# A change to a kernel

A Trainium2 kernel in Tile. Each change is traced through the code before it is run; then its result is given, and at the end why.

## The inputs

From the reference program:

~~~python
D_MODEL = 2048
BATCH = 1
SEQ = 512
DEPTH = 1
HEAD_DIM = 128
D_MIX = D_MODEL
FOX_HEADS = 8
NSA_HEADS = 8
NSA_KV_HEADS = 2
NSA_GROUP = NSA_HEADS // NSA_KV_HEADS
CMP_LEN = 32
CMP_STRIDE = 16
CMP_HIDDEN = 2 * HEAD_DIM
SLC_LEN = 64
SLC_TOPK = 16
WINDOW = 512
Q_BLOCK = 128
D_FF = ((8 * D_MODEL // 3 + 255) // 256) * 256
ROPE_THETA = 10000.0
NORM_EPS = 1e-6
MASK_VALUE = -1e30
SEL_BONUS = 1e6
D_IN = (3 * FOX_HEADS * HEAD_DIM + FOX_HEADS + NSA_HEADS * HEAD_DIM
        + 6 * NSA_KV_HEADS * HEAD_DIM + 3 * NSA_HEADS)
kernel_name = "hymba_fox_nsa_adaln_block"
_drawn_inputs = setup_inputs
def setup_inputs(seed: int = 0) -> dict:
    key = jax.random.key(seed)
    ks = jax.random.split(key, 24)
    f32 = jnp.float32
    nrm = lambda k, shape, s: jax.random.normal(k, shape, f32) * s
    L = DEPTH
    x = jax.random.normal(ks[0], (BATCH, SEQ, D_MODEL), f32)
    c = jax.random.normal(ks[1], (BATCH, D_MODEL), f32)
    offset = jax.random.randint(ks[2], (BATCH, 1), 0, 1024, dtype=jnp.int32)
    positions = offset + jnp.arange(SEQ, dtype=jnp.int32)[None, :]
    return {
        "x": x,
        "c": c,
        "positions": positions,
        "w_ada": nrm(ks[3], (L, D_MODEL, 6 * D_MODEL), 0.5 * D_MODEL ** -0.5),
        "b_ada": nrm(ks[4], (L, 6 * D_MODEL), 0.02),
        "norm_attn": 1.0 + nrm(ks[5], (L, D_MODEL), 0.02),
        "norm_ffn": 1.0 + nrm(ks[6], (L, D_MODEL), 0.02),
        "w_in": nrm(ks[7], (L, D_MODEL, D_IN), D_MODEL ** -0.5),
        "b_fgate": 2.0 + nrm(ks[8], (L, FOX_HEADS), 0.5),
        "cmp_pos": nrm(ks[9], (L, CMP_LEN, HEAD_DIM), 0.02),
        "w_kc1": nrm(ks[10], (L, CMP_LEN * HEAD_DIM, CMP_HIDDEN), (CMP_LEN * HEAD_DIM) ** -0.5),
        "w_kc2": nrm(ks[11], (L, CMP_HIDDEN, HEAD_DIM), CMP_HIDDEN ** -0.5),
        "w_vc1": nrm(ks[12], (L, CMP_LEN * HEAD_DIM, CMP_HIDDEN), (CMP_LEN * HEAD_DIM) ** -0.5),
        "w_vc2": nrm(ks[13], (L, CMP_HIDDEN, HEAD_DIM), CMP_HIDDEN ** -0.5),
        "beta_fox": 1.0 + nrm(ks[14], (L, FOX_HEADS * HEAD_DIM), 0.02),
        "beta_nsa": 1.0 + nrm(ks[15], (L, NSA_HEADS * HEAD_DIM), 0.02),
        "w_out": nrm(ks[16], (L, D_MIX, D_MODEL), D_MIX ** -0.5),
        "w_gate": nrm(ks[17], (L, D_MODEL, D_FF), D_MODEL ** -0.5),
        "w_up": nrm(ks[18], (L, D_MODEL, D_FF), D_MODEL ** -0.5),
        "w_down": nrm(ks[19], (L, D_FF, D_MODEL), D_FF ** -0.5),
        "final_norm": 1.0 + nrm(ks[20], (D_MODEL,), 0.02),
    }
def setup_inputs(seed=0):
    import zlib
    import numpy as np
    out = dict(_drawn_inputs(seed))
    spreads = {}
    factors = {'norm_attn': 8.0,
     'norm_ffn': 8.0,
     'cmp_pos': 8.0,
     'beta_fox': 8.0,
     'beta_nsa': 8.0,
     'final_norm': 2.878}
    for name, (base, spread) in spreads.items():
        noise = np.random.default_rng([zlib.crc32(name.encode()), seed]).standard_normal(out[name].shape)
        drawn = base * np.exp(spread * noise) if base else spread * noise
        out[name] = __import__('jax').numpy.asarray(drawn.astype(out[name].dtype))
    for name, factor in factors.items():
        out[name] = (out[name] * factor).astype(out[name].dtype)
    return out
~~~

## The kernel

This version passes the check below. Parts that the changes do not touch are left out, as marked.

~~~python
from contextlib import ExitStack
import numpy as np
import concourse.bass as bass
import concourse.tile as tile
from concourse import mybir
from concourse._compat import with_exitstack
F32 = mybir.dt.float32
F32R = mybir.dt.float32r
I32 = mybir.dt.int32
AF = mybir.ActivationFunctionType
OP = mybir.AluOpType
AX = mybir.AxisListType
P = 128
T = 512
NT = T // P
D = 2048
ND = D // P
DFF = 5632
HD = 128
FH = 8
NH = 8
EPS = 1e-6
# ... lines 23 to 29 stand in the diff
NCMP = 31
C_QF, C_KF, C_VF, C_FL = 0, 1024, 2048, 3072
C_QN, C_KC, C_VC = 3080, 4104, 4360
C_KS, C_VS, C_KW, C_VW, C_GN = 4616, 4872, 5128, 5384, 5640
D_IN = 5664
MAGIC = 12582912.0
TWO_PI = 6.283185307179586
PI_C = 3.1415925
GC = 0.7978845608028654
K_ID, K_FRQ, K_NEG, K_ONE = 0, 128, 129, 257
K_TRI, K_CM, K_CN = 258, 770, 898
K_ALL = 1026
def _constants():
    c = np.zeros((P, K_ALL), np.float32)
    i = np.arange(P)
    c[:, K_ID:K_ID + P] = np.eye(P, dtype=np.float32)
    c[:, K_ONE] = 1.0
# ... lines 47 to 52 left out
    q = np.arange(NT)[None, :, None] * P + i[:, None, None]
# ... lines 54 to 58 left out
def _pi_parts():
    out, rest = [], TWO_PI
    for _ in range(3):
        e = 2.0 ** (np.floor(np.log2(rest)) - 7)
        v = np.floor(rest / e) * e
        out.append(float(v))
        rest -= v
    out.append(float(np.float32(rest)))
    return out
@with_exitstack
def hymba_block(ctx: ExitStack, tc: tile.TileContext, x, c, positions, w_ada, b_ada, norm_attn,
# ... lines 70 to 73 left out
    w_ada, w_in, w_out = w_ada[0], w_in[0], w_out[0]
    w_gate, w_up, w_down = w_gate[0], w_up[0], w_down[0]
    w_kc1, w_kc2, w_vc1, w_vc2 = w_kc1[0], w_kc2[0], w_vc1[0], w_vc2[0]
    def pool(stack, name, bufs=1, **kw):
        return stack.enter_context(tc.tile_pool(name=name, bufs=bufs, **kw))
    con = pool(ctx, "con")
    aw = ExitStack()
    act = pool(aw, "act")
    wts = pool(aw, "wts")
# ... lines 83 to 86 left out
    def uid(s):
        n_uid[0] += 1
        return f"{s}_{n_uid[0]}"
    SETS = {"mm": 4, "s": 3, "o": 1}
    BANKS_A = ["mm"] * 4
    BANKS_B = ["s", "s", "s", "o"]
    ctx.enter_context(tc.manual_schedule(engines={mybir.EngineType.SP}))
    def bank(tag, shape=(P, T)):
        return ps.tile(list(shape), F32, tag=tag, name=uid("ps" + tag), bufs=SETS[tag])
    def split_ap(t):
        return t.bitcast(F32)
    cs = con.tile([P, K_TRI], F32, name="cs")
    nc.sync.dma_start(cs, cst[:, 0:K_TRI])
    ident = cs[:, K_ID:K_ID + P]
    one_col = cs[:, K_ONE:K_ONE + 1]
    md = ExitStack()
    mid = pool(md, "mid")
    st = ExitStack()
    early = pool(st, "early")
    st.enter_context(tc.manual_schedule())
    crow = early.tile([ND, P], F32, name="crow")
# ... lines 108 to 117 stand in the diff
    nc.gpsimd.dma_start(rows1[112:128], norm_ffn.rearrange("o (r p) -> (o r) p", p=P))
    rows2 = early.tile([64, P], F32, name="rows2")
    nc.gpsimd.dma_start(rows2[0:8], beta_fox.rearrange("o (r p) -> (o r) p", p=P))
    nc.gpsimd.dma_start(rows2[8:16], beta_nsa.rearrange("o (r p) -> (o r) p", p=P))
    nc.gpsimd.dma_start(rows2[16:32], final_norm.rearrange("(r p) -> r p", p=P))
    nc.gpsimd.dma_start(rows2[32:64], cmp_pos[0])
    posi = early.tile([P, T], I32, name="posi")
    nc.gpsimd.dma_start(posi, positions.to_broadcast([P, T]))
    bfg = con.tile([P, FH], F32, name="bfg")
    nc.gpsimd.dma_start(bfg, b_fgate.to_broadcast([P, FH]))
    sl = con.tile([P, ND], F32, name="sl")
    se = con.tile([P, ND], F32, name="se")
    b = bank("o")
    nc.tensor.transpose(b[:, 0:ND], crow, ident[0:ND, 0:ND])
    crow = b[:, 0:ND]
    nc.scalar.activation(se, crow, AF.Exp, scale=-1.0)
    nc.vector.tensor_scalar(se, se, 1.0, None, op0=OP.add)
    nc.vector.reciprocal(se, se)
    nc.vector.tensor_tensor(sl, crow, se, op=OP.mult)
    def rstd_of(ssum, n, name):
        v = con.tile([P, NT], F32, name=name)
        r = con.tile([P, NT], F32, name=name + "r")
        s = con.tile([P, NT], F32, name=name + "s")
        nc.vector.tensor_scalar(v, ssum, 1.0 / n, EPS, op0=OP.mult, op1=OP.add)
        nc.scalar.activation(s, v, AF.Sqrt)
        nc.vector.tensor_scalar(v, v, -0.5, None, op0=OP.mult)
        nc.vector.reciprocal(r, s)
        nc.vector.tensor_tensor(s, r, r, op=OP.mult)
        nc.vector.tensor_tensor(s, s, v, op=OP.mult)
        nc.vector.scalar_tensor_tensor(r, s, 1.5, r, op0=OP.add, op1=OP.mult)
        return r
    def rows_of(r, tag, s):
        b = bank(tag)
        for t in range(NT):
            nc.tensor.matmul(b[:, t * P:(t + 1) * P], r[:, t:t + 1].to_broadcast([P, P]), ident,
# ... lines 153 to 178 stand in the diff
    nc.vector.tensor_copy(vec[:, 0:P], b[:, 0:P])
    b = bank("s")
    nc.tensor.transpose(b[:, 0:64], rows2, ident[0:64, 0:64])
    nc.vector.tensor_copy(vec[:, P:], b[:, 0:64])
    b_mod = vec[:, 0:96]
    n_attn, n_ffn = vec[:, 96:112], vec[:, 112:128]
# ... lines 185 to 191 stand in the diff
        return fetch_w(parts, ct, nk, extra, src, width, bufs)()
    def fetch_w(parts, ct, nk=2, extra=None, src=None, width=T, bufs=3):
        pl = src or wts
        wr = pl.tile([P, nk, width], F32, tag="wr", name=uid("wr"), bufs=bufs)
        w = 0
        for part, n in parts:
            nc.sync.dma_start(wr[:, :, w:w + n], part(ct * nk * P, nk))
            w += n
        held = []
        def high():
            n_split[0] += 1
            if spare and n_split[0] % 3 == 0:
                both = spare[0].tile([P, 2, nk, width], F32R, tag="wx", name=uid("wx"), bufs=1)
                wh, wl = both[:, 0], both[:, 1]
            else:
                wh = pl.tile([P, nk, width], F32R, tag="wh", name=uid("wh"), bufs=2)
                wl = pl.tile([P, nk, width], F32R, tag="wl", name=uid("wl"), bufs=2)
            todo = [(slice(0, w), wr[:, :, 0:w])]
            if extra is not None:
                e = extra[:, ct * nk:(ct + 1) * nk, :]
                todo.append((slice(w, w + e.shape[2]), e))
            held.extend((wh, wl, todo))
            for sc, v in todo:
                nc.scalar.copy(wh[:, :, sc], v)
# ... lines 216 to 220 left out
        def halves():
# ... lines 222 to 227 left out
        def high_now():
            early_high.append(1)
            high()
        halves.high = high_now
        return halves
    def cols(wd, c0, n):
        def f(r0, nk):
            return wd[r0:r0 + nk * P, c0:c0 + n].rearrange("(k p) n -> p k n", p=P)
        return (f, n)
    def cols2(wd, c0, step, cnt, n):
        return [cols(wd, c0 + i * step, n) for i in range(cnt)]
    def mm_ws(dst, wh, wl, k, w0, ah, al, first, last):
        w = slice(w0, w0 + P)
        nc.tensor.matmul(dst, wh[:, k, w], ah, start=first, stop=False)
        nc.tensor.matmul(dst, wh[:, k, w], al, start=False, stop=False)
        nc.tensor.matmul(dst, wl[:, k, w], ah, start=False, stop=last)
    def mm_as(dst, wh, wl, ah, al, first, last, **kw):
        nc.tensor.matmul(dst, ah, wh, start=first, stop=False, **kw)
        nc.tensor.matmul(dst, al, wh, start=False, stop=False, **kw)
        nc.tensor.matmul(dst, ah, wl, start=False, stop=last, **kw)
    def gemm(parts, a, nchunk, outs, extra=None, order=None, n_ada=0, n_cmp=0, n_att=0, k0=0, k1=None,
             hook=None, start=0, first=()):
        order = list(range(nchunk)) if order is None else order
        for ct in range(k0 // 2, (nchunk if k1 is None else k1) // 2):
            i = ct - k0 // 2
            wh, wl = first[i]() if i < len(first) else load_w(parts, order[2 * ct] // 2, extra=extra)
# ... lines 254 to 262 left out
            if hook is not None:
# ... lines 264 to 267 left out
    def bank_pieces(out):
        kind, w0, n, b = out
        def ws(wh, wl, k, ahl, first, last):
            mm_ws(b, wh, wl, k, w0, *ahl, first, last)
        def tok(t):
            ts = slice(t * P, (t + 1) * P)
            def f(wh, wl, k, ahl, first, last):
                ah, al = ahl[0][:, ts], ahl[1][:, ts]
                if kind == "as":
                    mm_as(b[t][:, 0:n], wh[:, k, w0:w0 + n], wl[:, k, w0:w0 + n], ah, al, first, last)
                else:
                    pick = [v[:, k, 0:3 * P].rearrange("p (a b) -> p a b", b=P)[:, 0::2, :]
                            if kind == "as02" else v[:, k, w0:w0 + n] for v in (wh, wl)]
                    mm_as(b[t // 2][:, t % 2, :], pick[0], pick[1], ah, al,
                          first and t % 2 == 0, last, skip_group_check=True)
            return f
        return [ws] if kind == "ws" else [tok(t) for t in range(NT)]
    class Attention:
        def __init__(self):
            self.queue, self.wait, self.pv, self.credit = [], [], None, 0.0
        def step(self):
            if self.pv is not None:
                self.pv()
                self.pv = None
            if len(self.wait) >= LAG or (self.wait and not self.queue):
                it = self.wait.pop(0)
                it[1]()
                self.pv = it[2]
            if self.queue:
                it = self.queue.pop(0)
                it[0]()
                self.wait.append(it)
        def busy(self):
            return bool(self.queue or self.wait or self.pv)
        def run(self, n):
            self.credit += n
            while self.credit >= 1:
                self.credit -= 1
                if self.busy():
                    self.step()
        def drain(self):
            while self.busy():
                self.step()
    att = Attention()
    side_ada, side_cmp = [], []
    def pump(side, n):
        while n and side:
# ... lines 315 to 317 left out
            except StopIteration:
                side.pop(0)
    def ada_block(pl, sec, j, width=512, nj=2):
        acc = pl.tile([P, width], F32, tag="acc", name=uid("acc"), bufs=1)
        c0 = sec * D + j * width
        src = w_ada[:, c0:c0 + width].rearrange("(q p) n -> p q n", p=P)
        n = width // P
        for q0 in range(0, ND, nj):
            wr = wts.tile([P, nj, width], F32, tag="wr", name=uid("ad"), bufs=3)
            nc.sync.dma_start(wr, src[:, q0:q0 + nj, :])
            for q in range(nj):
                s = sl[:, q0 + q:q0 + q + 1]
                if q0 + q == 0:
                    nc.vector.tensor_scalar(acc, wr[:, q, :], s, None, op0=OP.mult)
                else:
                    nc.vector.scalar_tensor_tensor(acc, wr[:, q, :], s, acc, op0=OP.mult, op1=OP.add)
            yield
        b = bank("s")
        for i in range(n):
            nc.tensor.matmul(b[:, i:i + 1], acc[:, i * P:(i + 1) * P], one_col, start=True, stop=True,
                             skip_group_check=True)
        m0 = sec * ND + j * n
        nc.vector.tensor_tensor(mod[:, m0:m0 + n], b[:, 0:n], b_mod[:, m0:m0 + n], op=OP.add)
    a_vec = con.tile([P, 2, ND], F32, name="a_vec")
    def scale_vec(which, i0, n):
        s0 = (1 if which == 0 else 4) * ND + i0
        nv = n_attn if which == 0 else n_ffn
        nc.vector.scalar_tensor_tensor(a_vec[:, which, i0:i0 + n], mod[:, s0:s0 + n], 1.0,
                                       nv[:, i0:i0 + n], op0=OP.add, op1=OP.mult)
    def act_tile(name, i):
        h = act.tile([P, T], F32R, tag="ah", name=uid(name + "h"), bufs=ND)
# ... lines 349 to 362 stand in the diff
        nc.vector.tensor_tensor(l, t, split_ap(h), op=OP.subtract)
        u.append((h, l))
    cosT = sinT = None
    def tables():
        nonlocal cosT, sinT
        cosT = mid.tile([P, T], F32, tag="cos", name="cosT")
        sinT = mid.tile([P, T], F32, tag="sin", name="sinT")
        ang = posi.bitcast(F32)
        nc.scalar.copy(ang, posi)
# ... lines 372 to 378 stand in the diff
            yield
            nc.vector.tensor_scalar(kk, kk, MAGIC, None, op0=OP.subtract)
            yield
            cur = ang
            for pc in _pi_parts():
                nc.vector.scalar_tensor_tensor(dst, kk, -pc, cur, op0=OP.mult, op1=OP.add)
                cur = dst
                yield
            if turn:
                nc.vector.tensor_scalar(dst, dst, TWO_PI / 4, None, op0=OP.add)
                yield
            nc.vector.tensor_scalar(dst, dst, PI_C, -PI_C, op0=OP.min, op1=OP.max)
            yield
        for dst in (sinT, cosT):
            nc.scalar.activation(dst, dst, AF.Sin)
    S0 = [bank(t) for t in BANKS_B]
    S1 = [bank("mm") for _ in range(3)]
# ... lines 396 to 399 left out
    NJ = ND // 2
    HJ = NJ // 2
    def w_pairs(j):
        s1 = fetch_w(p_s1, j, src=early, width=3 * P, bufs=2)
        if j < HJ:
            return [fetch_w(p_qn, j), s1]
        i = 2 * (j - HJ)
# ... lines 407 to 409 left out
    def units(w, pr, outs, n):
        return [unit(w, k, 2 * pr + k, n, m, outs) for k in range(2) for m in range(len(outs))]
    def keep_half():
        nonlocal part
        part = mid.tile([P, 4, T], F32, tag="wx", name="part")
        for m in range(4):
            if m % 2:
                nc.vector.tensor_copy(part[:, m, :], S0[m])
            else:
                nc.scalar.copy(part[:, m, :], S0[m])
        S0[:] = [bank(t) for t in BANKS_B]
    xsp = dram.tile([ND, P, T], F32, name="xsp")
    SLOTS = 8 * NJ
    def due(step, what):
        for n in range(7, SLOTS, 8):
            if step == n + (LAGS0 if n == 7 else LAGS)[what]:
# ... lines 426 to 446 stand in the diff
        if i < 3 and 1 <= j - (r < 7) < NJ and i < len(fetched[j - (r < 7)]):
            fetched[j - (r < 7)][i].high()
        if j == 1 and r < 2:
            fetched[0][r].high()
        i = AT.get(r, 3) if j < NJ else AT_END.get(r, 3)
        if 1 < j <= NJ and i < len(fetched[j - 1]):
            w = fetched[j - 1][i]()
            halves.setdefault(j - 1, []).append(w)
            pr = 2 * (j - 1 - HJ) + i // 2
# ... lines 456 to 497 stand in the diff
            for k2, sec in ((0, 1), (1, 0)):
                m0 = sec * ND + 2 * jj
                nc.vector.tensor_tensor(mod[:, m0:m0 + 2], sums[jj][:, 2 * k2:2 * k2 + 2], b_mod[:, m0:m0 + 2],
                                        op=OP.add)
            scale_vec(0, jj * 2, 2)
            pend = [modulate(i) for i in (2 * jj, 2 * jj + 1)]
            if jj == 0:
                halves[0] = [fetched[0][0]()]
        n = due(step, 2)
        if n is not None:
            for p in pend:
                modulate_low(*p)
            jj = n // 8
            if jj == 0:
                halves[0].append(fetched[0][1]())
            if jj < HJ:
                todo += units(halves[jj][0], jj, S0, ND // 2) + units(halves[jj][1], jj, S1, ND)
            if jj == HJ - 1:
                todo.append(keep_half)
        n = due(step, 3 if step < SLOTS else 2)
        if n is not None and n // 8 >= HJ:
            todo += units(halves[n // 8][1], n // 8, S1, ND)
# ... lines 520 to 534 stand in the diff
    pb = pool(at, "pb")
    ca = pa.tile([P, K_ALL - K_CM], F32, name="ca")
    cmask, cneg = ca[:, 0:P], ca[:, P:]
    def sc_tile(name):
        return pa.tile([P, T], F32, tag="sc", name=uid(name), bufs=5)
    def pair(tag, bufs, name, shape=(P, T)):
        return (pa.tile(list(shape), F32R, tag=tag + "h", name=uid(name + "h"), bufs=bufs),
                pa.tile(list(shape), F32R, tag=tag + "l", name=uid(name + "l"), bufs=bufs))
    def roped(src, dst, scale, ct, snt, n):
        sw = sc_tile("sw")[:, 0:n]
        r = sc_tile("r")[:, 0:n]
        nc.scalar.activation(sw[0:64], src[64:128], AF.Copy, scale=scale)
        nc.scalar.activation(sw[64:128], src[0:64], AF.Copy, scale=scale)
        nc.vector.scalar_tensor_tensor(r, src, scale, ct, op0=OP.mult, op1=OP.mult)
        nc.gpsimd.tensor_tensor(sw, sw, snt, op=OP.mult)
        nc.gpsimd.tensor_tensor(r, r, sw, op=OP.add)
        h, l = dst
        nc.scalar.copy(h, r)
        nc.vector.tensor_tensor(l, r, split_ap(h), op=OP.subtract)
    def evac_pair(src, dst, scale=None):
        h, l = dst
        if scale is None:
            nc.scalar.copy(h, src)
            nc.vector.tensor_tensor(l, src, split_ap(h), op=OP.subtract)
        else:
            nc.scalar.activation(h, src, AF.Copy, scale=scale)
            nc.vector.scalar_tensor_tensor(l, src, scale, split_ap(h), op0=OP.mult, op1=OP.subtract)
# ... lines 562 to 566 left out
    def v_tiles():
        return (pb.tile([P, NT, 256], F32R, tag="vh", name=uid("vh"), bufs=2),
                pb.tile([P, NT, 256], F32R, tag="vl", name=uid("vl"), bufs=2))
    def v_banks():
        return [bank("mm", (P, 2, 256)) for _ in range(2)]
# ... lines 572 to 582 left out
    def compress(which, w1, w2d):
        hb = bank("s", (P, 256))
        for s in range(2):
            if s == 0:
                both = mid.tile([P, 2, 16, 64], F32R, tag="wx", name=uid("cA"))
                A = both[:, 0], both[:, 1]
            else:
                A = [pb.tile([P, 3 * NT + 1, P], F32R, tag="pt" + c, name=uid("cA"), bufs=1)
                     .rearrange("p a b -> p (a b)")[:, 0:1024].rearrange("p (l b) -> p l b", b=64) for c in "hl"]
            for g in range(2):
                raw = q_tmp("cr").rearrange("p (l b) -> p l b", b=32)
                nc.vector.tensor_tensor(
                    raw, S0[2 * which + g].rearrange("p (b l) -> p l b", l=16),
                    posT[:, 16 * s:16 * s + 16].unsqueeze(2).to_broadcast([P, 16, 32]), op=OP.add)
# ... lines 597 to 616 left out
        nc.scalar.copy(g1, hb[0:63])
        nc.vector.tensor_tensor(g2, g1, g1, op=OP.mult)
        nc.vector.tensor_scalar(g2, g2, 0.044715 * GC, GC, op0=OP.mult, op1=OP.add)
        nc.vector.tensor_tensor(g2, g2, g1, op=OP.mult)
        nc.scalar.activation(g2, g2, AF.Tanh)
        nc.vector.tensor_scalar(g2, g2, 1.0, 0.5, op0=OP.add, op1=OP.mult)
        nc.vector.tensor_tensor(g2, g1, g2, op=OP.mult)
        yield
        b = bank("s", (P, 2, 64))
        for m in range(2):
            nc.tensor.transpose(b[:, m, 0:63], g2[:, m * P:(m + 1) * P], ident[0:63, 0:63])
            nc.vector.tensor_copy(ht[:, m, :, 0:NCMP], b[:, m].rearrange("p (g b) -> p g b", b=32)[:, :, 0:NCMP])
        yield
        if which == 0:
            b = bank("s", (P, 2, 32))
# ... lines 632 to 636 left out
            nc.scalar.copy(sw[0:64], b[64:128])
            nc.scalar.copy(sw[64:128], b[0:64])
            for g in range(2):
                nc.vector.tensor_tensor(kr[:, g, 0:NCMP], b[:, g, 0:NCMP], cosT[:, 31::16], op=OP.mult)
                nc.vector.tensor_tensor(sw[:, g, 0:NCMP], sw[:, g, 0:NCMP], sinT[:, 31::16], op=OP.mult)
                nc.vector.tensor_tensor(kr[:, g, 0:NCMP], kr[:, g, 0:NCMP], sw[:, g, 0:NCMP], op=OP.add)
            nc.scalar.copy(kch, kr)
            nc.vector.tensor_tensor(kcl, kr, split_ap(kch), op=OP.subtract)
        else:
            for g in range(2):
                b = bank("s", (P, P))
                for m in range(2):
                    hr = pa.tile([P, 4, 32], F32, tag="hr", name=uid("hr"), bufs=1)
                    nc.vector.tensor_copy(hr, ht[:, m, g:g + 1, :].to_broadcast([P, 4, 32]))
# ... lines 651 to 654 left out
    def z_qn(g, nxt, **kw):
        Z = [bank("mm") for _ in range(4)]
        gemm([cols(w_in, C_QN + 512 * g, 512)], u, ND, [("ws", i * P, P, Z[i]) for i in range(4)], **kw)
        w = nxt()
        if g == 0:
            for i in range(4):
                nc.vector.tensor_tensor(part[:, i, :], part[:, i, :], Z[i], op=OP.add)
# ... lines 662 to 669 left out
    w_v0 = z_qn(0, lambda: ahead(p_v0, extra=wsm), k0=ND // 2, start=ND // 2, first=z_first)
    nc.sync.dma_start(ca, cst[:, K_CM:])
    side_cmp.append(compress(0, w_kc1, w_kc2))
    side_cmp.append(compress(1, w_vc1, w_vc2))
    bks = [bank("mm", (P, 288)) for _ in range(NT)]
    gemm(p_v0, u, ND, [("as", 0, 288, bks)], extra=wsm, n_cmp=7, first=w_v0)
# ... lines 676 to 679 left out
    zsm = pa.tile([P, NT, 32], F32, name="zsm")
    vn = {0: v_tiles()}
    for t in range(NT):
        nc.scalar.copy(zsm[:, t, :], bks[t][:, 256:288])
        evac_pair(bks[t][:, 0:256], (vn[0][0][:, t, :], vn[0][1][:, t, :]))
    lf = pa.tile([P, NT, 8], F32, name="lf")
    la = pa.tile([P, NT, 8], F32, name="la")
    lb = pa.tile([P, NT, 8], F32, name="lb")
    nc.vector.tensor_tensor(lf, zsm[:, :, 0:8], bfg[:, None, :].to_broadcast([P, NT, 8]), op=OP.add)
    nc.scalar.activation(la, lf, AF.Abs)
    nc.scalar.activation(la, la, AF.Exp, scale=-1.0)
    nc.scalar.activation(la, la, AF.Ln, bias=1.0)
    nc.vector.tensor_scalar(lb, lf, 0.0, None, op0=OP.min)
    nc.vector.tensor_tensor(lf, lb, la, op=OP.subtract)
    gate = pa.tile([P, NT, 24], F32, name="gate")
    nc.scalar.activation(gate, zsm[:, :, 8:32], AF.Exp, scale=-1.0)
    nc.vector.tensor_scalar(gate, gate, 1.0, None, op0=OP.add)
    nc.vector.reciprocal(gate, gate)
    b = bank("s")
    for t in range(NT):
        nc.tensor.matmul(b[0:8, t * P:], lf[:, t, :], tri[:, 0:T - t * P],
                         start=t == 0, stop=t == NT - 1)
    cumd = dram.tile([8, 4, T], F32, name="cumd")
    cum = [pa.tile([8, T], F32R, tag="sc", name=f"cum{i}", bufs=5) for i in range(4)]
    nc.scalar.copy(cum[0], b[0:8, :])
# ... lines 705 to 710 left out
    spare.append(mid)
    todo_ada = [(sec, j) for sec in (2, 3, 4) for j in range(4)]
    side_ada.extend(ada_block(pa, sec, j) for sec, j in todo_ada[:9])
    osp = dram.tile([FH + NH, P, T], F32, name="osp")
    osum = {}
    def branch_items(qp, kp, vp, v0, gcol, bias, pv_done, obank, first, pre=None):
        box = {}
        def score(t):
            def f():
                n = (t + 1) * P
                qs = slice(t * P, n)
                s = bank("s")[:, 0:n]
                nc.tensor.matmul(s, qp[0][:, qs], kp[0][:, 0:n], start=True, stop=False)
                nc.tensor.matmul(s, qp[0][:, qs], kp[1][:, 0:n], start=False, stop=False)
                nc.tensor.matmul(s, qp[1][:, qs], kp[0][:, 0:n], start=False, stop=bias is None)
                if bias is not None:
                    L, R, r0 = bias
                    nc.tensor.matmul(s, L[r0:r0 + 4, qs], R[r0:r0 + 4, 0:n], start=False, stop=True)
                nc.vector.tensor_tensor(s[:, qs], s[:, qs], cs[:, K_NEG:K_NEG + P], op=OP.add)
                mx = pa.tile([P, 1], F32, tag="mx", name=uid("mx"), bufs=4)
                ls = pa.tile([P, 1], F32, tag="ls", name=uid("ls"), bufs=4)
                nc.vector.tensor_reduce(mx, s, axis=AX.X, op=OP.max, negate=True)
                p = sc_tile("p")[:, 0:n]
                nc.scalar.activation(p, s, AF.Exp, bias=mx, accum_out=ls)
                nc.vector.reciprocal(ls, ls)
                if gcol is not None:
# ... lines 737 to 740 left out
        def flip(t):
            def f():
                if t == 0:
                    for c in "hl":
                        box[c] = pb.tile([P, 3 * NT + 1, P], F32R, tag="pt" + c, name=uid("pt"), bufs=1)
                tb = bank("s", (P, NT, P))
                for k in range(t + 1):
                    nc.tensor.transpose(tb[:, k, :], box["p", t][:, k * P:(k + 1) * P], ident)
                evac_pair(tb[:, 0:t + 1, :], [box[c][:, t:4 * t + 1:3, :] for c in "hl"])
            return f
        def pv():
            if first:
                obank["o"] = bank("o")
                if pre is not None:
                    pre(obank["o"])
            n = 3 * NT
            for i, (vi, pi, k) in enumerate([(vi, 0, k) for k in range(NT) for vi in range(2)]
                                            + [(0, 1, k) for k in range(NT)]):
                nc.tensor.matmul(obank["o"][:, k * P:], vp[vi][:, k, v0:v0 + P],
                                 box["hl"[pi]][:, 4 * k:3 * k + NT, :], start=first and pre is None and i == 0,
                                 stop=pv_done is not None and i == n - 1)
            if pv_done is not None:
                pv_done(obank["o"])
        return [(score(t), flip(t), pv if t == NT - 1 else None) for t in range(NT)]
    def head_out(grp, h):
        def f(ob):
            o = sc_tile("o")
            nc.scalar.copy(o, ob)
            nc.scalar.dma_start(osp[8 * grp + h], o)
            if h == 0:
                osum[grp] = [pa.tile([P, T], F32, tag="osum", name=f"osum{grp}")]
                nc.scalar.activation(osum[grp][0], ob, AF.Square)
                return
            sq = sc_tile("sq")
            nc.scalar.activation(sq, ob, AF.Square)
            if grp == 0 and h == FH - 1:
                osum[grp].append(sq)
            else:
                nc.gpsimd.tensor_tensor(osum[grp][0], osum[grp][0], sq, op=OP.add)
        return f
    def sum_rstd(tiles, n, tag, name, b=None):
        b = bank(tag) if b is None else b
        for i, a in enumerate(tiles):
            for t in range(NT):
                nc.tensor.matmul(b[:, t:t + 1], a[:, t * P:(t + 1) * P], one_col, start=i == 0 and t == 0,
                                 stop=i == len(tiles) - 1, skip_group_check=True)
        return rstd_of(b[:, 0:NT], n, name)
    def nsa_items(g):
        box = {}
        def score(t):
            def f():
                qs = slice(t * P, (t + 1) * P)
                sb = bank("s", (P, 4, 32))
# ... lines 794 to 799 left out
                mneg = cneg[:, 32 * t:32 * t + 32][:, None, :].to_broadcast([P, 4, 32])
                mone = cmask[:, 32 * t:32 * t + 32][:, None, :].to_broadcast([P, 4, 32])
                nc.vector.tensor_tensor(p, sb, mneg, op=OP.add)
                m4 = pa.tile([P, 4], F32, tag="m4", name=uid("m4"), bufs=2)
                nc.vector.tensor_reduce(m4, p, axis=AX.X, op=OP.max)
                nc.vector.tensor_tensor(p, p, m4.unsqueeze(2).to_broadcast([P, 4, 32]), op=OP.subtract)
                nc.scalar.activation(p, p, AF.Exp)
                nc.vector.tensor_tensor(p, p, mone, op=OP.mult)
                nc.vector.tensor_reduce(m4, p, axis=AX.X, op=OP.add)
                nc.vector.tensor_scalar(m4, m4, 1e-30, None, op0=OP.max)
                nc.vector.reciprocal(m4, m4)
                nc.vector.tensor_tensor(m4, m4, gate[:, t, 12 * g:12 * g + 12:3], op=OP.mult)
                nc.vector.tensor_tensor(p, p, m4.unsqueeze(2).to_broadcast([P, 4, 32]), op=OP.mult)
                box["p", t] = p
            return f
        def flip(t):
            def f():
# ... lines 817 to 819 left out
                tb = bank("s", (P, P))
                nc.tensor.transpose(tb, box["p", t].rearrange("p h b -> p (h b)"), ident)
                evac_pair(tb, (box["c"][0][:, qs], box["c"][1][:, qs]))
            return f
        items = [(score(t), flip(t), None) for t in range(NT)]
# ... lines 825 to 840 left out
    bkk = bank("mm")
    gemm(p_v1, u, ND, [("ws", P, P, bkk), ("as02", 0, 2 * P, bks)], n_ada=1, n_att=R_C, first=w_v1)
# ... lines 843 to 847 left out
    w_qk = z_qn(1, lambda: ahead(p_qk[0]), n_ada=1, n_att=R_D, first=w_q1)
# ... lines 849 to 852 left out
    def mix_chunk(src, i, rb):
        (nc.gpsimd if i >= FH or i % 2 else nc.vector).tensor_tensor(src, src, rb, op=OP.mult)
        h, l = act_tile("y", i)
        nc.scalar.activation(h, src, AF.Copy, scale=beta[:, i:i + 1])
        nc.vector.scalar_tensor_tensor(l, src, beta[:, i:i + 1], split_ap(h), op0=OP.mult, op1=OP.subtract)
# ... lines 858 to 862 left out
    def mix_nsa():
        while "r" not in rs_n:
            yield
        rb = rows_of(rs_n["r"], "s", q_tmp("rbn"))
# ... lines 867 to 874 left out
    for pr in range(4):
        Z = [bank("mm") for _ in range(4)]
        gemm(p_qk[pr], u, ND, [("ws", i * P, P, Z[i]) for i in range(4)], n_ada=1, n_att=R_F, first=w_qk)
# ... lines 878 to 880 left out
        for i in range(2):
# ... lines 882 to 885 left out
            qk.append((q, k))
        bks = v_banks()
        gemm(p_vf, u, ND, [("as2", 0, 256, bks)], n_ada=1, n_att=R_V,
             hook=mix_hook if pr == 3 else None, first=w_vf)
# ... lines 890 to 892 left out
        if pr % 2 == 0:
            L = mid.tile([P, T], F32R, tag="cos", name=uid("L"))
            R = mid.tile([P, T], F32R, tag="sin", name=uid("R"))
# ... lines 896 to 901 left out
        if pr == 0:
            att.queue.append((lambda: None,
                              lambda: rs_n.update(r=sum_rstd(osum[1], NH * HD, "s", "rsn")), None))
# ... lines 905 to 908 left out
    while "r" not in rs_n:
        att.step()
    pump(side_mix, 1000)
    def out_group(i0, n, tags):
        Z = [bank(t) for t in tags[:n]]
        return [cols(w_out, i0 * P, n * P)], y, ND, [("ws", m * P, P, Z[m]) for m in range(n)]
    order = list(range(8, 16)) + list(range(8))
# ... lines 916 to 918 left out
    rb = rows_of(sum_rstd(osum[0], FH * HD, "o", "rsf"), "o", q_tmp("rbf"))
# ... lines 920 to 937 left out
    def add_sq(src, i, acc, name):
        if i == 0:
            acc["t"] = sqp.tile([P, T], F32, tag="osum", name=name)
            nc.scalar.activation(acc["t"], src, AF.Square)
            return
        sq = sqp.tile([P, T], F32, tag="sq", name=uid("sq"), bufs=3)
        nc.scalar.activation(sq, src, AF.Square)
        if i < acc["n"]:
            nc.gpsimd.tensor_tensor(acc["t"], acc["t"], sq, op=OP.add)
        else:
            sum_tok(acc, sq, False, i == ND - 1)
    def sum_tok(acc, a, first, last):
        for t in range(NT):
            nc.tensor.matmul(acc["b"][:, t:t + 1], a[:, t * P:(t + 1) * P], one_col, start=first and t == 0,
                             stop=last, skip_group_check=True)
    def res_add(i0, Z, sec, acc, name):
        for m in range(len(Z)):
            i = i0 + m
            nc.vector.scalar_tensor_tensor(hT[i], Z[m], mod[:, sec * ND + i:sec * ND + i + 1], hT[i],
                                           op0=OP.mult, op1=OP.add)
            if acc is not None:
                add_sq(hT[i], i, acc, name)
# ... lines 960 to 964 left out
    raw, sums, hx, lx, hs, ls = {}, {}, {}, {}, {}, {}
    def w_load(s):
        g, k = divmod(s, KG)
# ... lines 968 to 971 left out
    def w_sums(s):
        f, t = raw[s], ring1.tile([P, 4, HT], F32, tag="sum", name=uid("sum"), bufs=2)
        nc.vector.tensor_tensor(t[:, 0:2, :], f[:, 1:3, :], f[:, 0:1, :].to_broadcast([P, 2, HT]), op=OP.add)
        nc.vector.tensor_tensor(t[:, 2, :], t[:, 0, :], f[:, 2, :], op=OP.add)
        nc.vector.tensor_tensor(t[:, 3, :], t[:, 2, :], f[:, 3, :], op=OP.add)
        sums[s] = t
    def x_high(s):
        hx[s] = ring1.tile([P, 3, HT], F32R, tag="hx", name=uid("hx"), bufs=3)
        nc.scalar.copy(hx[s], raw[s][:, 1:4, :])
    def x_low(s):
        lx[s] = ring1.tile([P, 3, HT], F32R, tag="lx", name=uid("lx"), bufs=4)
        nc.scalar.activation(lx[s], raw[s][:, 1:4, :], AF.Copy, scale=-1.0)
        nc.gpsimd.dma_start(split_ap(lx[s]), raw[s][:, 1:4, :], accum_op=OP.add)
    def s_high(s):
        hs[s] = ring1.tile([P, 4, HT], F32R, tag="hs", name=uid("hs"), bufs=2)
        nc.scalar.copy(hs[s], sums[s])
    def s_split(s):
# ... lines 989 to 991 left out
        nc.vector.tensor_tensor(ls[s], sums[s], split_ap(hs[s]), op=OP.subtract)
    V, tmix, ur = {}, {}, {}
    def u_raw(k):
        ur[k] = []
        for i in (k, k + KG):
            dst = hT[i] if k < 5 else ev.tile([P, T], F32, tag="ev", name=uid("ur"), bufs=6)
            nc.vector.scalar_tensor_tensor(dst, hT[i], a_vec[:, 1, i:i + 1], rb, op0=OP.mult, op1=OP.mult)
            ur[k].append(dst.rearrange("p (a b) -> p a b", b=HT))
# ... lines 1000 to 1007 left out
    def u_split(k):
        a, b = ur.pop(k)
        t = tmix.pop(k)
        h, l = (upool[k // 5].tile([P, 7, HT], F32R, tag="u" + c, name=uid("u" + c), bufs=5 if k < 5 else 3)
                for c in "hl")
        sa, sb = (mod[:, 3 * ND + i:3 * ND + i + 1] for i in (k, k + KG))
        for lo, n, v, sh in ((0, 1, a[:, 0:1, :], sa), (1, 2, b, sb), (3, 2, t[:, 0:2, :], None),
                            (5, 1, t[:, 2:3, :], dsh[:, k:k + 1]), (6, 1, t[:, 3:4, :], sb)):
            d = slice(lo, lo + n)
            if sh is None:
                nc.scalar.copy(h[:, d, :], v)
                nc.vector.tensor_tensor(l[:, d, :], v, split_ap(h)[:, d, :], op=OP.subtract)
            else:
                nc.scalar.activation(h[:, d, :], v, AF.Identity, bias=sh)
                nc.vector.scalar_tensor_tensor(l[:, d, :], v, sh, split_ap(h)[:, d, :], op0=OP.add, op1=OP.subtract)
# ... lines 1023 to 1026 left out
    def pe(s):
        g, k = divmod(s, KG)
# ... lines 1029 to 1032 left out
        for name, kind, wi, vi in PROD:
# ... lines 1034 to 1036 left out
            for j in range(2):
                o, js = B[name][:, j, :], slice(j * P, (j + 1) * P)
                nc.tensor.matmul(o, wh[:, wi, js], vh[:, vi, :], start=k == 0 and j == 0, stop=False,
                                 skip_group_check=True)
                nc.tensor.matmul(o, wh[:, wi, js], vl[:, vi, :], start=False, stop=False, skip_group_check=True)
                nc.tensor.matmul(o, wl[:, wi, js], vh[:, vi, :], start=False, stop=k == KG - 1,
                                 skip_group_check=True)
    def ev_tile():
        return ev.tile([P, 2, HT], F32, tag="ev", name=uid("ev"), bufs=6)
    def evac(g):
        g2, g1, u1, u2 = (ev_tile() for _ in range(4))
        tt = nc.vector.tensor_tensor
        nc.scalar.copy(g2, B["P1"])
        tt(g1, g2, B["P2"], op=OP.add)
        tt(g2, g2, B["P6"], op=OP.subtract)
        tt(u1, g2, B["P7"], op=OP.add)
        tt(g2, g2, B["P5"], op=OP.subtract)
        tt(u2, B["P5"], u1, op=OP.subtract)
        tt(g2, g2, B["P3"], op=OP.add)
        tt(u1, u1, B["P4"], op=OP.add)
# ... lines 1057 to 1065 left out
    side_ada.extend(ada_block(pf, sec, j) for sec, j in todo_ada[9:])
    for i0, n, g in ((0, 4, g0), (4, 2, g1), (6, 4, BANKS_A), (10, 4, BANKS_B), (14, 2, BANKS_A)):
# ... lines 1068 to 1070 left out
        def x_hook(ct):
            if ct == k0 // 2 + 2:
                for i in range(i0, i0 + n):
                    nc.sync.dma_start(hT[i], xsp[i])
            if i0 == 10 and 2 <= ct < 8:
                w_load(ct - 2)
            if i0 == 14:
                if ct == 2:
                    hsum["b"] = bank("s")
# ... lines 1080 to 1096 left out
    dsh = con.tile([P, KG], F32, name="dsh")
    nc.vector.tensor_tensor(dsh, mod[:, 3 * ND + KG:4 * ND], mod[:, 3 * ND:3 * ND + KG], op=OP.subtract)
    r2 = rstd_of(hsum["b"][:, 0:NT], D, "rs2")
# ... lines 1100 to 1104 left out
    kk = ExitStack()
    ps2 = pool(kk, "ps2", space=bass.MemoryType.PSUM, reuse_waits="tile")
# ... lines 1107 to 1111 left out
    def ada_load(n):
        j, q = divmod(n, 4)
        ada5[n] = ring2.tile([P, 4, HT], F32, tag="tmix", name=uid("ad"), bufs=2)
# ... lines 1115 to 1120 left out
            acc5[j] = ring2.tile([P, HT], F32, tag="acc", name=uid("acc"), bufs=2)
# ... lines 1122 to 1124 left out
    def ada_sum(j):
        b = ps2.tile([P, T], F32, tag="y", name=uid("py"), bufs=8)
        acc = acc5.pop(j)
        for i in range(2):
            nc.tensor.matmul(b[:, i:i + 1], acc[:, i * P:(i + 1) * P], one_col, start=True, stop=True,
                             skip_group_check=True)
# ... lines 1131 to 1144 left out
    for s in range(S):
# ... lines 1146 to 1148 left out
        if s + 3 < KG:
            u_raw(s + 3)
            if s + 3 == KG - 1:
                rs.close()
                upool.append(pool(us1, "u1", side="right", reuse_waits="tile"))
# ... lines 1154 to 1188 left out
    wts = region("wts2")
# ... lines 1190 to 1266 left out
def kernel(**inputs):
# ... lines 1268 to 1271 left out
    for name in _INS + ["cst"]:
        a = _constants() if name == "cst" else np.ascontiguousarray(inputs[name])
        arrays[f"in_{name}_dram"] = a
        args.append(nc.dram_tensor(f"in_{name}_dram", a.shape, mybir.dt.from_np(a.dtype),
                                   kind="ExternalInput").ap())
    args.append(nc.dram_tensor("out_0_dram", (1, T, D), F32, kind="ExternalOutput").ap())
# ... lines 1278 to 1281 left out
~~~

## The check

Each version is built for the chip and then run in the instruction-level simulator with its race detector on. The run must end, and the outputs must be finite and agree with the reference within bounds. A version can fail by a data race, a semaphore race, a deadlock, NaN or inf, wrong values, a read of memory that it has not written, or a refusal by the build. The simulator fills memory that was never written with NaN and refuses most reads of bytes that still belong to an earlier tile. Tile gives a tile its slot at its first write; tiles of one tag take their slots in the order in which the code first writes them, while other ready work may be reordered; a deadlock over slots is found when the kernel is built.

## Change 1, to the kernel above

~~~diff
--- before.py
+++ after.py
@@ -23,7 +23,8 @@
 ADW = 8
 LAG = 2
 LAGS = 2, 3, 5, 7
-LAGS0 = 1, 2, 3, 0
+LAGS0 = 1, 1, 2, 0
+TAB = 44
 KEEP = 9
 R_C, R_D, R_F, R_V = 1.0, 1.0, 1.0, 0.6
 SCALE = HD ** -0.5
@@ -108,10 +109,9 @@
     nc.sync.dma_start(crow, c[0].rearrange("(q p) -> q p", p=P))
     xtok = {}
     for t in range(NT):
-        for g in range(2):
-            xt = early.tile([P, 2, T], F32, tag="adw", name=uid("xtok"), bufs=ADW)
-            nc.sync.dma_start(xt, x[t * P:(t + 1) * P, g * 1024:(g + 1) * 1024].rearrange("p (a b) -> p a b", b=T))
-            xtok[t, g] = xt
+        for g in range(4):
+            xtok[t, g] = act.tile([P, T], F32, tag="al", name=uid("xtok"), bufs=ND)
+            nc.sync.dma_start(xtok[t, g], x[t * P:(t + 1) * P, g * T:(g + 1) * T])
     rows1 = early.tile([P, P], F32, name="rows1")
     nc.gpsimd.dma_start(rows1[0:96], b_ada.rearrange("o (r p) -> (o r) p", p=P))
     nc.gpsimd.dma_start(rows1[96:112], norm_attn.rearrange("o (r p) -> (o r) p", p=P))
@@ -153,26 +153,47 @@
                              start=True, stop=True)
         nc.scalar.copy(s, b)
         return s
-    ssq = con.tile([P, NT], F32, name="ssq")
     ssq4 = early.tile([P, NT, 4], F32, name="ssq4")
     xT = early.tile([P, ND, T], F32, name="xT")
+    std = early.tile([P, NT], F32, name="std")
     tags = BANKS_A + BANKS_B
-    for t in range(NT):
+    def squares(t):
         for g in range(4):
-            src = xtok[t, g // 2][:, g % 2, :]
+            junk = early.tile([P, T], F32, tag="mt", name=uid("junk"), bufs=2)
+            if g % 2 == 0:
+                nc.scalar.activation(junk, xtok[t, g], AF.Square, accum_out=ssq4[:, t, g:g + 1])
+            else:
+                nc.vector.scalar_tensor_tensor(junk, xtok[t, g], 1.0, xtok[t, g], op0=OP.mult, op1=OP.mult,
+                                               accum_out=ssq4[:, t, g:g + 1])
+    def token_scale(t):
+        v, r, s = (early.tile([P, 1], F32, name=uid("rs1")) for _ in range(3))
+        nc.vector.tensor_reduce(v, ssq4[:, t, :], axis=AX.X, op=OP.add)
+        nc.vector.tensor_scalar(v, v, 1.0 / D, EPS, op0=OP.mult, op1=OP.add)
+        nc.scalar.activation(s, v, AF.Sqrt)
+        nc.vector.tensor_scalar(v, v, -0.5, None, op0=OP.mult)
+        nc.vector.reciprocal(r, s)
+        nc.vector.tensor_tensor(s, r, r, op=OP.mult)
+        nc.vector.tensor_tensor(s, s, v, op=OP.mult)
+        nc.vector.scalar_tensor_tensor(r, s, 1.5, r, op0=OP.add, op1=OP.mult)
+        diag = early.tile([P, P], F32, tag="diag", name=uid("diag"), bufs=2)
+        nc.vector.tensor_scalar(diag, ident, r, None, op0=OP.mult)
+        nc.vector.scalar_tensor_tensor(std[:, t:t + 1], v, -2.0, r, op0=OP.mult, op1=OP.mult)
+        return diag
+    def turn(t, diag):
+        for g in range(4):
             b = bank(tags[(t * 4 + g) % 8], (P, 4, P))
             for i in range(4):
-                nc.tensor.transpose(b[:, i, :], src[:, i * P:(i + 1) * P], ident)
+                nc.tensor.matmul(b[:, i, :], xtok[t, g][:, i * P:(i + 1) * P], diag, start=True, stop=True)
             dst = xT[:, 4 * g:4 * g + 4, t * P:(t + 1) * P]
-            junk = early.tile([P, T], F32, tag="mt", name=uid("junk"), bufs=2)
-            if g % 2 == 0:
-                nc.scalar.activation(junk, src, AF.Square, accum_out=ssq4[:, t, g:g + 1])
+            if g == 3:
                 nc.vector.tensor_copy(dst, b)
             else:
-                nc.vector.scalar_tensor_tensor(junk, src, 1.0, src, op0=OP.mult, op1=OP.mult,
-                                               accum_out=ssq4[:, t, g:g + 1])
                 nc.scalar.copy(dst, b)
-    nc.vector.tensor_reduce(ssq, ssq4, axis=AX.X, op=OP.add)
+    squares(0)
+    for t in range(NT - 1):
+        diag = token_scale(t)
+        squares(t + 1)
+        turn(t, diag)
     vec = con.tile([P, P + 64], F32, name="vec")
     b = bank("s")
     nc.tensor.transpose(b[:, 0:P], rows1, ident)
@@ -185,7 +206,6 @@
     beta = vec[:, 128:144]
     fin = vec[:, 144:160]
     posT = vec[:, 160:192]
-    rstd1 = rows_of(rstd_of(ssq, D, "rs1"), "mm", early.tile([P, T], F32, name="rstd1"))
     mod = con.tile([P, 96], F32, name="mod")
     spare, n_split = [], [0]
     def load_w(parts, ct, nk=2, extra=None, src=None, width=T, bufs=3):
@@ -349,14 +369,11 @@
         l = act.tile([P, T], F32R, tag="al", name=uid(name + "l"), bufs=ND)
         return h, l
     u = []
-    xn = [act.tile([P, T], F32, tag="al", name=f"xn{i}", bufs=ND) for i in range(ND)]
-    def norm_x(i):
-        nc.vector.tensor_tensor(xn[i], xT[:, i, :], rstd1, op=OP.mult)
     def modulate(i):
         h = act.tile([P, T], F32R, tag="ah", name=uid("uh"), bufs=ND)
         t = early.tile([P, T], F32, tag="mt", name=uid("mt"), bufs=2)
         for dst in (h, t):
-            nc.scalar.activation(dst, xn[i], AF.Identity, scale=a_vec[:, 0, i:i + 1], bias=mod[:, i:i + 1])
+            nc.scalar.activation(dst, xT[:, i, :], AF.Identity, scale=a_vec[:, 0, i:i + 1], bias=mod[:, i:i + 1])
         return h, t
     def modulate_low(h, t):
         l = act.tile([P, T], F32R, tag="al", name=uid("ul"), bufs=ND)
@@ -372,7 +389,7 @@
         nc.vector.tensor_scalar(ang, ang, cs[:, K_FRQ:K_FRQ + 1], None, op0=OP.mult)
         yield
         for dst, turn in ((sinT, 0.0), (cosT, 0.25)):
-            kk = mid.tile([P, T], F32, tag="wx", name=uid("kk"))
+            kk = early.tile([P, T], F32, tag="kk", name=uid("kk"), bufs=1)
             nc.vector.tensor_scalar(kk, ang, 1.0 / TWO_PI, turn, op0=OP.mult, op1=OP.add)
             yield
             nc.vector.tensor_scalar(kk, kk, MAGIC, None, op0=OP.add)
@@ -426,21 +443,52 @@
                 return n
     def on_pe(n):
         j, r = divmod(n, 8)
-        return r < 5 if j == 0 else j <= HJ and 2 <= r < 6
-    tiles, accs, rows, sums, halves, fetched, todo = {}, {}, {}, {}, {}, {}, []
+        return r < 6 if j == 0 else j < 3 and 2 <= r < 6
+    tiles, accs, sums, halves, fetched, todo = {}, {}, {}, {}, {}, []
     extra_work = tables()
     AT, AT_END = {0: 0, 1: 1, 3: 2}, {0: 0, 1: 1, 5: 2}
-    norms = {4: (0, 1), 5: (2,), 6: (3,), 8: (4, 5)}
-    norms.update({9 + i: (6 + i,) for i in range(10)})
+    def load_ada(n):
+        j, r = divmod(n, 8)
+        tiles[n] = early.tile([P, 2, T], F32, tag="adw", name=uid("ad"), bufs=ADW)
+        for i, sec in ((0, 1), (1, 0)):
+            c0 = sec * D + j * 256
+            nc.sync.dma_start(tiles[n][:, :, i * 256:(i + 1) * 256],
+                              w_ada[:, c0:c0 + 256].rearrange("(q p) n -> p q n", p=P)[:, 2 * r:2 * r + 2, :])
+    def accumulate(n):
+        jj, q0 = n // 8, 2 * (n % 8)
+        if q0 == 0:
+            accs[jj] = early.tile([P, T], F32, tag="acc", name=uid("acc"), bufs=2)
+        acc = accs[jj]
+        for q in range(1 if on_pe(n) else 2):
+            sc1 = sl[:, q0 + q:q0 + q + 1]
+            if q0 + q == 0:
+                nc.vector.tensor_scalar(acc, tiles[n][:, q, :], sc1, None, op0=OP.mult)
+            else:
+                nc.vector.scalar_tensor_tensor(acc, tiles[n][:, q, :], sc1, acc, op0=OP.mult, op1=OP.add)
+    def columns(jj, src, one, last):
+        first = jj not in sums
+        if first:
+            sums[jj] = bank("mm")
+        for i in range(4):
+            nc.tensor.matmul(sums[jj][:, i:i + 1], src[:, i * P:(i + 1) * P], one,
+                             start=first and i == 0, stop=last, skip_group_check=True)
+    stdr = []
+    def std_row():
+        stdr.append(rows_of(std, "mm", early.tile([P, T], F32, name="stdr")))
+    def plain_x(i):
+        nc.vector.tensor_tensor(xT[:, i, :], xT[:, i, :], stdr[0], op=OP.mult)
+        nc.sync.dma_start(xsp[i], xT[:, i, :])
+    for n in range(3):
+        load_ada(n)
+    diag = token_scale(NT - 1)
+    accumulate(0)
+    turn(NT - 1, diag)
+    plain = list(range(ND))
     step = 0
     while step < SLOTS + 8 or todo:
         j, r = divmod(step, 8)
-        if j < NJ:
-            tiles[step] = early.tile([P, 2, T], F32, tag="adw", name=uid("ad"), bufs=ADW)
-            for i, sec in ((0, 1), (1, 0)):
-                c0 = sec * D + j * 256
-                nc.sync.dma_start(tiles[step][:, :, i * 256:(i + 1) * 256],
-                                  w_ada[:, c0:c0 + 256].rearrange("(q p) n -> p q n", p=P)[:, 2 * r:2 * r + 2, :])
+        if j < NJ and step not in tiles:
+            load_ada(step)
         if r == (3 if j else 7) and j < NJ:
             fetched[j] = w_pairs(j)
         i = {7: 0, 0: 1, 1: 2}.get(r, 3)
@@ -456,42 +504,15 @@
             if j > HJ and i != 1:
                 todo += units(w, pr, S0, ND)
         n = step - 1
-        if 0 <= n < SLOTS:
-            jj, q0 = n // 8, 2 * (n % 8)
-            if q0 == 0:
-                accs[jj] = early.tile([P, T], F32, tag="acc", name=uid("acc"), bufs=2)
-            acc = accs[jj]
-            for q in range(1 if on_pe(n) else 2):
-                sc1 = sl[:, q0 + q:q0 + q + 1]
-                if q0 + q == 0:
-                    nc.vector.tensor_scalar(acc, tiles[n][:, q, :], sc1, None, op0=OP.mult)
-                else:
-                    nc.vector.scalar_tensor_tensor(acc, tiles[n][:, q, :], sc1, acc, op0=OP.mult, op1=OP.add)
-        if step in norms:
-            for i in norms[step]:
-                norm_x(i)
+        if 1 <= n < SLOTS:
+            accumulate(n)
         n = step - 2
         if 0 <= n < SLOTS and on_pe(n):
-            jj, q = n // 8, 2 * (n % 8) + 1
-            first = n == 0 or not on_pe(n - 1)
-            if first:
-                rows[jj] = bank("mm")
-            nc.tensor.matmul(rows[jj], sl[:, q:q + 1].to_broadcast([P, P]), tiles[n][:, 1, :],
-                             start=first, stop=not on_pe(n + 1))
-            if not on_pe(n + 1):
-                row = early.tile([1, T], F32, tag="row", name=uid("row"), bufs=2)
-                nc.scalar.copy(row, rows[jj][0:1, :])
-                rows[jj] = row
+            q = 2 * (n % 8) + 1
+            columns(n // 8, tiles[n][:, 1, :], sl[:, q:q + 1], False)
         n = due(step, 0)
         if n is not None:
-            jj = n // 8
-            sums[jj] = bank("mm")
-            srcs = ([(rows.pop(jj), one_col[0:1, :])] if jj in rows else []) + [(accs.pop(jj), one_col)]
-            for av, one in srcs:
-                for i in range(4):
-                    nc.tensor.matmul(sums[jj][:, i:i + 1], av[:, i * P:(i + 1) * P], one,
-                                     start=i == 0 and one is srcs[0][1], stop=one is one_col,
-                                     skip_group_check=True)
+            columns(n // 8, accs.pop(n // 8), one_col, True)
         n = due(step, 1)
         if n is not None:
             jj = n // 8
@@ -520,15 +541,23 @@
         for _ in range(3 if step >= 8 * HJ + LAGS[3] else 1 + (len(todo) > KEEP)):
             if todo:
                 todo.pop(0)()
-        if step >= 14:
+        if step >= TAB:
             next(extra_work, None)
+        if step == SLOTS - 8:
+            std_row()
+        if step >= SLOTS + 2:
+            for _ in range(2):
+                if plain:
+                    plain_x(plain.pop(0))
         step += 1
         if step == SLOTS + 6:
             z_first = [fetch_w(p_qn, HJ + i) for i in range(3)]
             w = z_first[0]()
             z_first[0] = lambda w=w: w
-    for i in range(ND):
-        nc.sync.dma_start(xsp[i], xT[:, i, :])
+    for i in plain:
+        plain_x(i)
+    for _ in extra_work:
+        pass
     st.close()
     at = ExitStack()
     pa = pool(at, "pa")
~~~

### Trace

1. Hunks in order.
   - `LAGS0` becomes 1, 1, 2, 0; `TAB = 44` is new.
   - `xtok` becomes sixteen [P,512] tiles in `act` tag "al" (bufs 16) in place of eight "adw" tiles.
   - `ssq` goes and `std` comes. `squares`, `token_scale` and `turn` replace the transpose loop; tag "diag" (bufs 2) and twelve [P,1] tiles are new.
   - `rstd1` goes. The `xn` tiles and `norm_x` go, and `modulate` reads `xT`.
   - `kk` moves from `mid` "wx" to `early` "kk".
   - The loop gets `load_ada`, `accumulate`, `columns`, `std_row` and `plain_x`; `rows` and `row` go; `on_pe` changes.
   - `xsp` stores move into the loop's tail, and the tables start at step 44.

2. Is the scaling by matmul right? `matmul(b[:, i, :], xtok[t, g][:, i*P:(i+1)*P], diag)` gives lhsT.T @ rhs: features on partitions, tokens on columns, each column times its token's r. Four writes fill one 2 KiB bank, each `start=True, stop=True` on its own 128 columns. A later start clears the bank's bits but not its data (Trainium skill, PSUM), and nothing accumulates, so four finished products remain. Both operands are fp32 in SBUF, and the output is fp32 in PSUM.

3. Arithmetic of `token_scale`: v = ms+eps, s = sqrt(v), v = -0.5(ms+eps), r = 1/s, s = r*r*v, r = (s+1.5)*r, a Newton step. `std` = (v*-2)*r = sqrt(ms+eps). So `xT` times `stdr` gives x back to a few fp32 roundings. `ssq4[:, t, 0:4]` is written by g=0,2 on ScalarE and g=1,3 on VectorE before `token_scale(t)`: `squares(0)` precedes the loop, `squares(t+1)` precedes the next trip, and `squares(3)` comes in trip t=2. `std` gets columns 0..2 in the loop and column 3 before step 0.

4. Diag slots: diag 0 and 1 take the two. Diag 2 comes in trip 2, after `turn(0)` has read diag 0; diag 3 comes after `turn(1)` has read diag 1. No wait points forward.

5. The three [P,1] tiles carry `uid("rs1")` names and no tag. Could they share one slot and block? `rstd_of` makes its tiles the same way, by name only, and keeps v, r and s live together. Distinct names give distinct slots.

6. Does `turn(3)` meet taken banks? `S0` and `S1` were requested earlier, but a slot comes at the first write. `turn(3)` uses tags[(12+g)%8] = s, s, s, o, evacuated before any `S0` unit, which is queued at step 9 at the earliest. The two `vec` banks on "s" have been copied out by then. No bank is held against it.

7. Tag "mm": four slots, of which `S1` holds three from steps 14 to 16 on. Is one enough?
   - sums[0] is first written at step 2 (n=0) and read at step 8.
   - sums[1] opens at step 12 (n=10), closes at 17 and is read at 15+3=18.
   - sums[2] opens at 20 (n=18) and is read at 26.
   - sums[3] opens at 33 and is read at 34; the later ones do likewise. sums[5] is read at 50.
   - `std_row` runs at step 56, after `due` has handled that step. sums[6] opens at 57, after the `stdr` copy in code order.
   At most one extra bank is live, so no circular slot wait forms.

8. Long accumulation in `sums[jj]`. At n=0, i=0 starts and clears the bits for the bank; i=1..3 with `start=False` find clear bits and overwrite. At n=1 all four columns add. Other matmuls in between go to other banks, so their starts leave these bits alone. The final `columns(0, accs.pop(0), one_col, True)` at step 8 adds. For jj=3 onward the single call starts at i=0 and stops everywhere. Is every q counted? For on_pe n, VectorE takes q0 and PE takes q0+1; otherwise VectorE takes both. With j=0, n=0..5 go to PE at steps 2..7; n=6,7 are accumulated at steps 7 and 8, and 7 precedes the pop. Complete.

9. The shortened first lag: at step 8 `fetched[0][0].high()` is called at the top, and `halves[0] = [fetched[0][0]()]` comes later in the step. At step 9 `fetched[0][1].high()` precedes `fetched[0][1]()`. The body of `halves` is left out in part, but the order high, then call, is kept. `fetched[0]` exists since step 7. `modulate(0)` at step 8 reads `xT[:, 0, :]` over all 512 tokens, and `turn(3)` wrote the last 128 before the loop. Written in full.

10. Tag "al": sixteen `xtok` tiles fill sixteen slots. The first `modulate_low` allocation is at step 9, after the last read in `turn(3)`. The sizes agree (2 KiB), and the removed `xn` tiles no longer claim slots.

11. `load_ada(0..2)` runs before the loop, and `step not in tiles` skips 0, 1, 2. `accumulate(0)` runs outside and `1 <= n` takes the rest once. With eight "adw" slots, tile n's last read is at step n+2 at latest, before tile n+8 is loaded. "acc" has two slots: acc 1 begins at step 9, and acc 0 was read at step 8.

12. Does `plain_x` overwrite `xT` too soon? Its first use is at the end of step 66. The last modulate, jj=7, is at 63+3=66, earlier in that step. ScalarE reads and the VectorE overwrite are a write after read on one tile, which Tile orders; the store then waits for VectorE. Steps 66..71 take twelve tiles; the rest go in the loop's further steps or in `for i in plain`. `stdr[0]` exists from step 56. The store sits on SP ahead of weight loads, but the VectorE operations it waits for stand earlier in the code and need no later load.

13. Tables: 18 yields (1 + 8 + 9) and a nineteenth resume, steps 44 to 62, so `cosT` and `sinT` are finished before `st.close()`. `part` holds `mid` "wx" from about step 43; `kk` no longer uses it. The second `kk` first writes after the first's last read, in order on one engine. The local `turn` in `tables` shadows the function only there.

14. Space in `early`, by partition: removed `rstd1` 2048 and `row` 2×2048, 6144 in all. Added `stdr` 2048, `kk` 2048, diag 1024, `std` 32 and twelve small tiles 384, 5536 in all. `con` shrinks. The total falls.

15. Weighing: no fault followed. The riskiest new access is the in-place `plain_x` write to `xT`, closed by the step 66 order and Tile's tracking. Next is the long-open `sums` bank, closed by reads at steps 8, 18 and 26 before the next opening. The forecast is a pass.

Verdict before the run: it passes the check (chance of passing: 88 in 100).

### Result

The version passed the check.

## Why change 1 passed

A near version deadlocked:

~~~text
DeadlockException: Deadlock detected!
Tile kk_202_996 (needed by I-997, InstTensorScalarPtr from kernel.py::393) is waiting for a slot of tag 'wx' of pool 'mid' (bufs=1); all of that tag's slots are held by part_948.
Tile wr_223_1109 (needed by I-1110, InstDMACopy from kernel.py::218) is waiting for a slot of tag 'wr' of pool 'wts' (bufs=3); all of that tag's slots are held by wr_192_938, wr_193_940, wr_222_1107.
If the tiles on a line above must be live at the same time, raise bufs= for their tag or give some of them another tag.
  line 1307, in kernel: with tile.TileContext(nc) as tc:
~~~

From that version to this one:

~~~diff
--- before.py
+++ after.py
@@ -390,5 +390,5 @@
         yield
         for dst, turn in ((sinT, 0.0), (cosT, 0.25)):
-            kk = mid.tile([P, T], F32, tag="wx", name=uid("kk"))
+            kk = early.tile([P, T], F32, tag="kk", name=uid("kk"), bufs=1)
             nc.vector.tensor_scalar(kk, ang, 1.0 / TWO_PI, turn, op0=OP.mult, op1=OP.add)
             yield
~~~

The easiest place to break was the move of the tables from `step >= 14` to `step >= TAB`, with `TAB = 44`. `tables()` yields 18 times, so from step 14 it was done by step 32. `keep_half` is queued at step 36 (n = 31, lag 5), behind the units already in `todo`. When popped, at about step 43, it takes `tag="wx"` of `mid` for `part`. From step 44 the first `kk` write comes at step 45, while `part` still holds the slot. In the printed code `part` is read only in `z_qn(0, ...)`, as `part[:, i, :]` plus `Z[i]`, and that stands after the `for _ in extra_work` drain and `st.close()`.

The near version kept `mid.tile(... tag="wx")`, and its message says so: `kk_202_996` waits for tag 'wx' (bufs=1), held by `part_948`. The `wr` line is likely a consequence, since the stalled program order keeps the weight tiles' readers back.

Here `kk = early.tile([P, T], F32, tag="kk", ..., bufs=1)` has its own tag. The second `kk` waits only for VectorE reads of the first, which come earlier. The deciding rule, from the message and the stated check, is that a tile needs a free slot of its tag at its first write, and a holder released only by later code closes a cycle where, as here, that later code needs work that stands behind the stalled write. In the earlier kernel, the start at step 14 protected the shared tag.

The trace in hindsight. Step 13 decided it: 18 yields and a nineteenth resume cover steps 44 to 62, `part` takes "wx" from about step 43, and `kk` no longer uses that tag. It did not say that `part` is read only after the tables end, which is what makes the shared slot fatal. The pass settles for the build and simulator the slot doubts of steps 5, 7 and 10, the space sum of step 14, and the in-place `plain_x` order of step 12. Step 5 rested on an inference about distinct names, and step 9 on the body of `halves`, which is partly left out. Behaviour on a chip: not run.

To carry over. When a change delays work that borrows a tag with bufs=1, list who now holds that slot at the new first write, and check whether the holder's last read comes before or after the delayed work in the code.
